# A change to a kernel

A Trainium2 kernel in raw Bass for eight cores. Each change is traced through the code before it is run; then its result is given, and at the end why.

## The reference

~~~python
import math
import jax, jax.numpy as jnp
from jax import lax
import numpy as np
D_MODEL = 1024
BATCH = 4
SEQ = 8192
DEPTH = 1
HEAD_DIM = 64
HEADS_PER_GROUP = 4
DILATED_PATTERNS = ((128, 1), (512, 4), (2048, 16))
N_GROUPS_A = 3
N_HEADS_A = N_GROUPS_A * HEADS_PER_GROUP
ATTN_WIDTH = N_HEADS_A * HEAD_DIM
ATTN_OUT_WIDTH = HEADS_PER_GROUP * HEAD_DIM
ALIBI_SPAN = 8.0
MASK_VALUE = -1e30
CONV_WIDTH = 768
CONV_K = 3
N_BRANCHES = 2
IN_COLS = 3 * ATTN_WIDTH + 3 * CONV_WIDTH + N_BRANCHES * D_MODEL
N_EXPERT_GROUPS = 4
EXPERTS_PER_GROUP = 8
N_EXPERTS = N_EXPERT_GROUPS * EXPERTS_PER_GROUP
TOP_K_WITHIN = 2
EXPERT_FF = 512
RMS_EPS = 1e-6
kernel_name = "hybrid_dilated_attn_shortconv_hmoe_encoder"
def rmsnorm(x, g):
    xf = x.astype(jnp.float32)
    y = xf * lax.rsqrt(jnp.mean(xf * xf, axis=-1, keepdims=True) + RMS_EPS) * g.astype(jnp.float32)
    return y.astype(x.dtype)
def alibi_slopes(n):
    return np.array([2.0 ** (-ALIBI_SPAN * (i + 1) / n) for i in range(n)], dtype=np.float32)
def dilated_window_attention(q, k, v, window, dilation, slopes):
    B, S, H, E = q.shape
    half = window // (2 * dilation)
    blk = half
    L = S // dilation
    nblk = -(-L // blk)
    Lp = nblk * blk
    def strided(a):
        return a.reshape(B, L, dilation, H, E).transpose(0, 2, 1, 3, 4)
    qs = jnp.pad(strided(q), ((0, 0), (0, 0), (0, Lp - L), (0, 0), (0, 0)))
    qs = qs.reshape(B, dilation, nblk, blk, H, E)
    def neighbours(a):
        ap = jnp.pad(strided(a), ((0, 0), (0, 0), (blk, Lp - L + blk), (0, 0), (0, 0)))
        return jnp.concatenate(
            [ap[:, :, s * blk:s * blk + Lp].reshape(B, dilation, nblk, blk, H, E) for s in range(3)],
            axis=3)
    ks = neighbours(k)
    vs = neighbours(v)
    scores = jnp.einsum('bdnqhe,bdnkhe->bdnhqk', qs, ks).astype(jnp.float32) * (E ** -0.5)
    qi = jnp.arange(blk)[:, None]
    kc = jnp.arange(3 * blk)[None, :]
    delta = kc - blk - qi
    key_pos = jnp.arange(nblk)[:, None, None] * blk - blk + kc[None]
    valid = (jnp.abs(delta) <= half)[None] & (key_pos >= 0) & (key_pos < L)
    dist = (jnp.abs(delta) * dilation).astype(jnp.float32)
    scores = scores - slopes.astype(jnp.float32)[:, None, None] * dist
    scores = jnp.where(valid[:, None], scores, MASK_VALUE)
    m = jnp.max(scores, axis=-1, keepdims=True)
    p = jnp.exp(scores - m)
    denom = jnp.sum(p, axis=-1, keepdims=True)
    out = jnp.einsum('bdnhqk,bdnkhe->bdnqhe', p, vs.astype(jnp.float32))
    out = out / jnp.moveaxis(denom, 3, 4)
    lse = jnp.moveaxis((m + jnp.log(denom))[..., 0], 3, 4)
    out = out.reshape(B, dilation, Lp, H, E)[:, :, :L].transpose(0, 2, 1, 3, 4).reshape(B, S, H, E)
    lse = lse.reshape(B, dilation, Lp, H)[:, :, :L].transpose(0, 2, 1, 3).reshape(B, S, H)
    return out, lse
def dilated_attention_mixer(q, k, v):
    B, S, _ = q.shape
    shp = (B, S, N_GROUPS_A, HEADS_PER_GROUP, HEAD_DIM)
    q, k, v = q.reshape(shp), k.reshape(shp), v.reshape(shp)
    slopes = jnp.asarray(alibi_slopes(N_HEADS_A).reshape(N_GROUPS_A, HEADS_PER_GROUP))
    outs, lses = [], []
    for g, (window, dilation) in enumerate(DILATED_PATTERNS):
        o, l = dilated_window_attention(q[:, :, g], k[:, :, g], v[:, :, g], window, dilation, slopes[g])
        outs.append(o)
        lses.append(l)
    outs = jnp.stack(outs, axis=0)
    w = jax.nn.softmax(jnp.stack(lses, axis=0), axis=0)
    merged = jnp.sum(w[..., None] * outs, axis=0)
    return merged.reshape(B, S, ATTN_OUT_WIDTH).astype(q.dtype)
def short_conv_mixer(b_gate, c_gate, x_in, conv_w):
    u = c_gate * x_in
    kern = conv_w.astype(u.dtype)[:, None, :]
    conv = lax.conv_general_dilated(u, kern, window_strides=(1,), padding=((CONV_K // 2, CONV_K // 2),),
                                    dimension_numbers=('NWC', 'WIO', 'NWC'), feature_group_count=CONV_WIDTH)
    return b_gate * conv
def hierarchical_moe(h, w_route_group, b_route_group, w_route_expert, b_route_expert, w1, w3, w2):
    B, S, D = h.shape
    t = h.reshape(B * S, D)
    coarse = (t @ w_route_group).astype(jnp.float32) + b_route_group.astype(jnp.float32)
    fine = (t @ w_route_expert).astype(jnp.float32) + b_route_expert.astype(jnp.float32)
    fine = fine.reshape(-1, N_EXPERT_GROUPS, EXPERTS_PER_GROUP)
    p_group = jax.nn.softmax(coarse, axis=-1)
    g_idx = lax.top_k(coarse, 1)[1][:, 0]
    pg = jnp.take_along_axis(p_group, g_idx[:, None], axis=1)[:, 0]
    fine_sel = jnp.take_along_axis(fine, g_idx[:, None, None], axis=1)[:, 0]
    p_exp = jax.nn.softmax(fine_sel, axis=-1)
    top_vals, top_idx = lax.top_k(p_exp, TOP_K_WITHIN)
    gate_w = pg[:, None] * top_vals / jnp.sum(top_vals, axis=-1, keepdims=True)
    expert_id = g_idx[:, None] * EXPERTS_PER_GROUP + top_idx
    combine = jnp.sum(jax.nn.one_hot(expert_id, N_EXPERTS, dtype=jnp.float32) * gate_w[..., None], axis=1)
    combine = combine.astype(t.dtype)
    out = jnp.zeros_like(t)
    for e in range(N_EXPERTS):
        hid = jax.nn.silu(t @ w1[e]) * (t @ w3[e])
        out = out + combine[:, e:e + 1] * (hid @ w2[e])
    return out.reshape(B, S, D)
def setup_inputs(seed: int = 0) -> dict:
    key = jax.random.key(seed)
    ks = jax.random.split(key, 20)
    f32 = jnp.float32
    D = D_MODEL
    def nrm(k, shape, fan_in):
        return jax.random.normal(k, shape, f32) * (fan_in ** -0.5)
    return {
        "x": jax.random.normal(ks[0], (BATCH, SEQ, D), f32),
        "norm_mix_g": 1.0 + 0.02 * jax.random.normal(ks[1], (DEPTH, D), f32),
        "w_in": nrm(ks[2], (DEPTH, D, IN_COLS), D),
        "b_gate": 0.01 * jax.random.normal(ks[3], (DEPTH, N_BRANCHES * D), f32),
        "conv_w": nrm(ks[4], (DEPTH, CONV_K, CONV_WIDTH), CONV_K),
        "w_attn_out": nrm(ks[5], (DEPTH, ATTN_OUT_WIDTH, D), ATTN_OUT_WIDTH),
        "w_conv_out": nrm(ks[6], (DEPTH, CONV_WIDTH, D), CONV_WIDTH),
        "w_out": nrm(ks[7], (DEPTH, D, D), D),
        "norm_ffn_g": 1.0 + 0.02 * jax.random.normal(ks[8], (DEPTH, D), f32),
        "w_route_group": nrm(ks[9], (DEPTH, D, N_EXPERT_GROUPS), D),
        "b_route_group": 0.01 * jax.random.normal(ks[10], (DEPTH, N_EXPERT_GROUPS), f32),
        "w_route_expert": nrm(ks[11], (DEPTH, D, N_EXPERTS), D),
        "b_route_expert": 0.01 * jax.random.normal(ks[12], (DEPTH, N_EXPERTS), f32),
        "w1": nrm(ks[13], (DEPTH, N_EXPERTS, D, EXPERT_FF), D),
        "w3": nrm(ks[14], (DEPTH, N_EXPERTS, D, EXPERT_FF), D),
        "w2": nrm(ks[15], (DEPTH, N_EXPERTS, EXPERT_FF, D), EXPERT_FF),
        "norm_final_g": 1.0 + 0.02 * jax.random.normal(ks[16], (D,), f32),
    }
def reference(x, norm_mix_g, w_in, b_gate, conv_w, w_attn_out, w_conv_out, w_out, norm_ffn_g,
              w_route_group, b_route_group, w_route_expert, b_route_expert, w1, w3, w2, norm_final_g):
    B, S, D = x.shape
    split_at = [ATTN_WIDTH, 2 * ATTN_WIDTH, 3 * ATTN_WIDTH,
                3 * ATTN_WIDTH + CONV_WIDTH, 3 * ATTN_WIDTH + 2 * CONV_WIDTH, 3 * ATTN_WIDTH + 3 * CONV_WIDTH]
    for l in range(DEPTH):
        h = rmsnorm(x, norm_mix_g[l])
        proj = h @ w_in[l]
        q, k, v, bg, cg, xin, gate_logits = jnp.split(proj, split_at, axis=-1)
        y_a = dilated_attention_mixer(q, k, v) @ w_attn_out[l]
        y_b = short_conv_mixer(bg, cg, xin, conv_w[l]) @ w_conv_out[l]
        gates = jax.nn.sigmoid(gate_logits + b_gate[l]).reshape(B, S, N_BRANCHES, D)
        merged = gates[:, :, 0] * y_a + gates[:, :, 1] * y_b
        x = x + merged @ w_out[l]
        h2 = rmsnorm(x, norm_ffn_g[l])
        x = x + hierarchical_moe(h2, w_route_group[l], b_route_group[l], w_route_expert[l],
                                 b_route_expert[l], w1[l], w3[l], w2[l])
    return rmsnorm(x, norm_final_g)
~~~

## The kernel

This version passes the check below. Parts that the changes do not touch are left out, as marked.

~~~python
import numpy as np
from contextlib import ExitStack
import concourse.bass as bass
import concourse.mybir as mybir
from concourse.bass_utils import run_bass_kernel_spmd
F32 = mybir.dt.float32
BF16 = mybir.dt.bfloat16
I32 = mybir.dt.int32
AF = mybir.ActivationFunctionType
ALU = mybir.AluOpType
AX = mybir.AxisListType
D = 1024
# ... lines 13 to 21 left out
NE = 32
# ... lines 23 to 27 left out
NTOK = 2 * U
NTT = NTOK // 128
NSLOT_T = 95
NTK = 96
RING = 6
WROW = 12288
RC = 128 + 128 + 32 + 4 + 8 + 1 + 5 + 2
# ... lines 35 to 41 left out
        self.fn = fn
# ... lines 43 to 48 left out
class Buf:
    __slots__ = ("name", "w", "r", "sem", "cnt", "bar")
    def __init__(self, name, bar=True):
        self.name = name
        self.bar = bar
        self.w = None
        self.r = {}
        self.sem = None
        self.cnt = 0
class Sched:
# ... lines 59 to 72 left out
    def _wait(self, eng, ev):
        if ev is None:
            return
        sem, val = ev
        if eng == "pe" and sem is self.esem["pe"]:
            return
        key = id(sem)
        if self.waited[eng].get(key, 0) >= val:
            return
        self.waited[eng][key] = val
        self.prog[eng].append(("w", None, sem, val))
# ... lines 84 to 90 left out
    def _commit(self, ev, reads, writes):
        sem, val = ev
# ... lines 93 to 97 left out
    def op(self, eng, fns, reads=(), writes=()):
        self._deps(eng, reads, writes)
        if not isinstance(fns, (list, tuple)):
            fns = [fns]
        calls = [f(REC) for f in fns]
        for c in calls[:-1]:
            self.prog[eng].append(("i", c, None, 0))
        self.ecnt[eng] += 1
        sem = self.esem[eng]
        self.prog[eng].append(("i", calls[-1], sem, 1))
        ev = (sem, self.ecnt[eng])
        self._commit(ev, reads, writes)
        self.ninstr += len(fns)
        return ev
    def dma(self, q, fn, reads=(), writes=(), sembuf=None):
        self._deps(q, reads, writes)
        b = sembuf
        if b.sem is None:
# ... lines 116 to 119 left out
            else:
                b.sem = self.es.enter_context(self.nc.semaphore("ds%d" % self.nsem))
# ... lines 122 to 125 left out
        self.prog[q].append(("i", fn(REC), b.sem, 16))
# ... lines 127 to 129 left out
    def replay(self, eng, e):
        for kind, c, sem, inc in self.prog[eng]:
# ... lines 132 to 135 left out
            else:
# ... lines 137 to 151 left out
                if sem is not None:
# ... lines 153 to 158 left out
    def run(self, eng, fn, reads=()):
# ... lines 160 to 171 left out
def build_nc(NU):
    nc = bass.Bass("TRN2", target_bir_lowering=False)
    es_outer = ExitStack()
    with es_outer as es:
        S = Sched(nc, es)
# ... lines 177 to 219 left out
        b_const = Buf("const")
# ... lines 221 to 225 left out
        arena = sb("arena", [128, ARENA // 4], F32)
        def view(off, shape, dt):
            n = 1
            for s_ in shape[1:]:
                n *= s_
            esz = 2 if dt == BF16 else 4
            nb = n * esz
            assert off % 4 == 0 and nb % 4 == 0 and off + nb <= ARENA, (off, nb)
            ap = arena[:, off // 4:(off + nb) // 4]
            if dt != F32:
                ap = ap.bitcast(dt)
            if len(shape) == 3:
                ap = ap.rearrange("p (a b) -> p a b", a=shape[1])
            elif len(shape) == 4:
                ap = ap.rearrange("p (a b c) -> p a b c", a=shape[1], b=shape[2])
            return ap
        KB = 1024
        banks = [es.enter_context(nc.psum_tensor("bank%d" % i, [128, 512], F32)) for i in range(8)]
        pb = [Buf("bank%d" % i) for i in range(8)]
# ... lines 245 to 248 left out
        rc = sb("rconst_sb", [128, RC], F32)[:, :]
        Lb = sb("lower_bf", [128, 128], BF16)[:, :]
        ones_sq = sb("ones_sq", [128, 128], BF16)[:, :]
        iob = sb("iota_bf", [128, 128], BF16)[:, :]
        b_rc2 = Buf("rc2")
        S.dma("pool", lambda e: e.dma_start(out=ident_bf[:, :], in_=ident_d[:, :]), writes=[b_ident], sembuf=b_ident)
        def load_consts():
            for q, b, dst, src in (
                    ("sp", b_const, g1col[:, :], g1_d[:, :]),
                    ("sp", b_const, g2col[:, :], g2_d[:, :]),
                    ("sp", b_const, bgate[:, :], bg_d[:, :]),
                    ("sp", b_const, cwcol[:, :, :], cw_d.rearrange("p (c k) -> p c k", k=3)),
                    ("sp", b_const, br_bc[:, 0:4], brg_d.partition_broadcast(128)),
                    ("sp", b_const, br_bc[:, 4:36], bre_d.partition_broadcast(128)),
                    ("sp", b_const, kbias[:, :], kb_d[:, :]),
                    ("sp", b_const, rc[:, :], rc_d[:, :]),
                    ("pool", b_constp, wr_bf[:, :, 0:4], wrg_d.rearrange("(c p) n -> p c n", p=128)),
                    ("pool", b_constp, wr_bf[:, :, 4:36], wre_d.rearrange("(c p) n -> p c n", p=128))):
                S.dma(q, lambda e, dst=dst, src=src: e.dma_start(out=dst, in_=src), sembuf=b)
            for b in (b_const, b_constp):
# ... lines 269 to 275 left out
        def norm_rstd(si):
# ... lines 277 to 280 left out
            S.op("pool", lambda e: e.tensor_scalar(out=cb, in0=ca, scalar1=1.0 / D, scalar2=1e-6, op0=ALU.mult, op1=ALU.add),
# ... lines 282 to 284 left out
        def norm_fin(src_ap, src_bufs, gcol, dst_ap, dst_buf, xn_ap, xn_buf, si, pbank, on_dve=False):
            st = b_stat[si % 64]
            cc = stat_c[:, si % 64:si % 64 + 1]
            if on_dve:
                S.op("dve", lambda e: e.tensor_scalar(out=xn_ap, in0=src_ap, scalar1=cc, scalar2=None, op0=ALU.mult),
# ... lines 290 to 296 left out
            S.op("dve", lambda e: e.tensor_tensor(out=dst_ap, in0=pt[:, :, :], in1=gcol[:, :].unsqueeze(2).to_broadcast([128, 8, 128]), op=ALU.mult),
                 reads=[pb[pbank], b_const], writes=[dst_buf])
        b_wb = Buf("wb", bar=False)
        pc = [0]
        def precast(n):
            if pc[0] >= 3 * NE:
                return
            S._wait("pool", (S.esem["pe"], S.ecnt["pe"]))
            while n > 0 and pc[0] < 3 * NE:
# ... lines 306 to 308 left out
                js = slice(j * 4096, (j + 1) * 4096)
                S.dma("pool", lambda e, ex=ex, js=js: e.dma_start(out=wb_d[ex][:, js], in_=wexp_d[ex][:, js]), sembuf=b_wb)
            b_wb.w = (b_wb.sem, b_wb.cnt)
        logits = view(198 * KB, [128, NTT, 36], F32)
        b_log = Buf("logits")
# ... lines 314 to 332 left out
        class P1:
# ... lines 334 to 344 left out
                    norm_sq(self.xts[k], [self.bxt[k]], self.sq, b_sq, self.si0 + i)
                    norm_rstd(self.si0 + i)
            def fin(self, i):
                k, m = i % len(self.xts), i % len(self.xns)
# ... lines 349 to 354 stand in the diff
            wqkv = view(A1 + 16 * KB, [128, 3, 8, 256], BF16)
            b_wqkv = [Buf("wqkv_%d" % j) for j in range(3)]
            ab_sb = view(A3 + 12 * KB, [128, 6, 512], F32)
            b_ab = Buf("abias")
# ... lines 359 to 362 left out
            if u == 0:
# ... lines 364 to 369 left out
                S.op("dve", lambda e: e.memset(ones_sq[:, :], 1.0), writes=[b_rc2])
# ... lines 371 to 382 left out
                S.op("dve", [lambda e: e.tensor_copy(out=Lb[:, :], in_=rc[:, 0:128]), lambda e: e.tensor_copy(out=iob[:, :], in_=rc[:, 128:256])],
                     reads=[b_const], writes=[b_rc2])
# ... lines 385 to 401 left out
            NSL = 4
# ... lines 403 to 417 left out
            for g in range(3):
# ... lines 419 to 424 left out
                def evac(dst, src, reads, writes):
                    nonlocal evac_i
                    evac_i += 1
                    if evac_i % 2 == 0:
                        S.op("act", lambda e: e.copy(out=dst, in_=src), reads=reads, writes=writes)
                    else:
                        S.op("dve", lambda e: e.tensor_copy(out=dst, in_=src), reads=reads, writes=writes)
                for c in range(2):
                    for tb in range(4):
                        bk = pbi % 4
                        pbi += 1
                        t0 = hcol(u, HALO + tb * 512)
                        S.op("pe", [lambda e, dc=dc, bk=bk, c=c, t0=t0: e.matmul(banks[bk][:, :], lhsT=wqkv[:, 0, dc, c * 128:(c + 1) * 128],
                                                                              rhs=hT[:, dc, t0:t0 + 512], start=(dc == 0), stop=(dc == 7))
                                    for dc in range(8)], reads=[bw[0], b_hT[t0 // 512]], writes=[pb[bk]])
                        S.op("act", lambda e: e.copy(out=q_sb[0:64, c, 0, tb * 512:(tb + 1) * 512], in_=banks[bk][0:64, :]), reads=[pb[bk]], writes=[b_q])
                        S.op("dve", lambda e: e.tensor_copy(out=q_sb[64:128, c, 1, tb * 512:(tb + 1) * 512], in_=banks[bk][64:128, :]), reads=[pb[bk]], writes=[b_q])
                precast(1)
                for c in range(2):
                    if c == 1:
                        precast(1)
                    for e0, kn in kblocks:
                        bk = pbi % 4
                        pbi += 1
                        t0 = hcol(u, e0)
                        S.op("pe", [lambda e, dc=dc, bk=bk, c=c, t0=t0, kn=kn: e.matmul(banks[bk][:, 0:kn], lhsT=wqkv[:, 1, dc, c * 128:(c + 1) * 128],
                                                                              rhs=hT[:, dc, t0:t0 + kn], start=(dc == 0), stop=(dc == 7))
                                    for dc in range(8)], reads=[bw[1]] + b_hT[t0 // 512:(t0 + kn - 1) // 512 + 1], writes=[pb[bk]])
                        evac(k_sb[:, c, e0 - kbase:e0 - kbase + kn], banks[bk][:, 0:kn], [pb[bk]], [b_k])
# ... lines 454 to 456 left out
                for i0 in range(0, len(vlist), 2):
                    if i0 == 8:
                        precast(1)
                    bk = pbi % 4
# ... lines 461 to 486 left out
                def emit_S(i):
                    r, j, kk = steps[i]
                    kt = j + kk
                    bk = 2 + (i % NSL)
# ... lines 491 to 505 left out
                def emit_rest(i):
                    r, j, kk = steps[i]
# ... lines 508 to 510 left out
                    nb = 6 + ((i // 2) % 2)
# ... lines 512 to 524 left out
                    if kk == 1:
                        qs = r + dil * 128 * j
                        dst = acc_od[:, :, sl_(qs, dil)]
# ... lines 528 to 605 left out
            def conv_out(c, tb, it):
# ... lines 607 to 616 left out
                S.op("dve", lambda e: e.tensor_tensor(out=ybT[:, c, o:o + 512], in0=c1, in1=banks[4 + ss][:, :], op=ALU.mult),
# ... lines 618 to 641 left out
            if u + 1 < NU:
# ... lines 643 to 653 left out
            for dcol in range(8):
# ... lines 655 to 657 left out
                for tb in range(4):
                    if tb == 1 or (tb == 3 and dcol < 4):
                        precast(1)
                    blk = slice(tb * 512, (tb + 1) * 512)
                    ob0 = hcol(u, HALO + tb * 512)
                    oblk = slice(ob0, ob0 + 512)
                    gs = 2 * (it4 % 2)
                    bYA, bYB, bG0, bG1 = [(4 * it4 + i) % 7 for i in range(4)]
                    if u + 1 < NU and it4 < 24:
# ... lines 667 to 671 left out
                    if it4 in (26, 28, 30):
                        k = (it4 - 26) // 2
                        if u + 1 < NU:
                            for ev in [b_xt[k].w] + list(b_xt[k].r.values()):
# ... lines 676 to 691 left out
                    S.op("act", lambda e: e.activation(out=g0s, in_=banks[bG0][:, :], func=AF.Sigmoid, bias=bgate[:, dcol:dcol + 1]),
                         reads=[pb[bG0], b_const], writes=[b_gt[gs]])
                    S.op("act", lambda e: e.activation(out=g1s, in_=banks[bG1][:, :], func=AF.Sigmoid, bias=bgate[:, 8 + dcol:9 + dcol]),
                         reads=[pb[bG1], b_const], writes=[b_gt[gs + 1]])
                    S.op("dve", lambda e: e.tensor_tensor(out=g0s, in0=g0s, in1=banks[bYA][:, :], op=ALU.mult),
                         reads=[pb[bYA]], writes=[b_gt[gs]])
                    S.op("dve", lambda e: e.tensor_tensor(out=g1s, in0=g1s, in1=banks[bYB][:, :], op=ALU.mult),
                         reads=[pb[bYB]], writes=[b_gt[gs + 1]])
                    S.op("dve", lambda e: e.tensor_tensor(out=mrg[:, dcol, blk], in0=g0s, in1=g1s, op=ALU.add),
# ... lines 701 to 707 left out
            def p4_wout(ot):
                for half in range(2):
                    bk = (ot % 2) * 2 + half
                    hs = slice(half * 512, (half + 1) * 512)
                    S.op("pe", [lambda e, dcol=dcol: e.matmul(banks[bk][:, :], lhsT=mrg[:, dcol, ot * 128:(ot + 1) * 128],
                                                              rhs=wout_sb[:, dcol, hs], start=(dcol == 0), stop=(dcol == 7))
                                for dcol in range(8)], reads=[b_mrg[ot // 4], b_wout], writes=[pb[bk]])
                    S.op("dve", lambda e: e.tensor_tensor(out=acc[ot % NXI][:, hs], in0=banks[bk][:, :], in1=acc[ot % NXI][:, hs], op=ALU.add),
                         reads=[pb[bk]], writes=[b_xin[ot % NXI]])
# ... lines 717 to 720 left out
                S.dma("sp", lambda e: e.dma_start(out=xn_d[r0:r0 + 128, :], in_=xns4[i]), reads=[b_xn4[i]], sembuf=b_xn4[i])
                S.dma("sp", lambda e: e.dma_start(out=x1_d[r0:r0 + 128, :], in_=acc[ot % NXI]), reads=[b_xin[ot % NXI]], sembuf=b_xin[ot % NXI])
            def p4_router(ot):
                bk = 7
                S.op("pe", [lambda e, dc=dc: e.matmul(banks[bk][:, 0:36], lhsT=h2T[ot % 3][:, dc, :], rhs=wr_bf[:, dc, :],
# ... lines 726 to 732 stand in the diff
                p1 = P1(u + 1, 24, 8, [view((166 + 4 * i) * KB, [128, D], F32) for i in range(4)], b_xt[0:4], xs_, b_xn[0:2], sqm, (6,), 40, False)
                for i in range(4):
                    p1.dma(i)
            for ot in range(3):
                p4_wout(ot)
# ... lines 738 to 744 stand in the diff
                    norm_sq(acc[(ot + 2) % NXI], [b_xin[(ot + 2) % NXI]], sq4, b_sq4, ot + 2)
                    norm_rstd(ot + 2)
                p4_rest(ot)
                if ot >= 1:
                    p4_router(ot - 1)
                if ot >= 1 and ot + NXI - 1 < NT_OWN:
                    load_xin(ot + NXI - 1)
                if u + 1 < NU:
                    if ot % 2 == 0:
                        p1.stat(ot // 2)
                    else:
                        p1.fin(ot // 2)
                        p1.dma(ot // 2 + 4)
# ... lines 758 to 766 stand in the diff
        tok2_i = view(KEEP + 256, [128, NTK], I32)
# ... lines 768 to 818 stand in the diff
        ntl_i = rv([128, NE], I32)
        epx = [rv([128, 16 + NE]) for _ in range(2)]
        offs = rv([128, NE])
        Sv = cmpj
        SE = tmp4.rearrange("p t g e -> p t (g e)")
        hi_f = rv([128, 2, T])
        lo_f = rv([128, 2, T])
        lo_b = rv([128, 2, T], BF16)
        hi_b = rv([128, 2, T], BF16)
        lo_i = rv([128, 2, T], I32)
        tokp = rv([128, NTK])
        tokf = rv([128, NTK])
        ge = rv([128, NE])
        gm1 = rv([128, NE])
        nem = rv([128, NE])
        ek = rv([128, 4])
        cmp6 = rv([128, 5])
# ... lines 836 to 849 stand in the diff
        ring_at = lambda r, o, n: ring8[:, bass.ds(r + 2 * o, 2 * n)].bitcast(BF16)
        regs = {}
        def ring_load(j):
            def go(e):
                regs["ld"] = (S.reg(e, "ld_e", tab_i[j:j + 1, 0:1], NE - 1), S.reg(e, "ld_s", tab_i[j:j + 1, 2:3], (RING - 1) * WB, 1024),
# ... lines 855 to 858 left out
                                              cond=Late(lambda: regs["ld"][2])),
                  reads=[b_wb], writes=[b_ring[j % RING]], sembuf=b_ring[j % RING])
        def gather(j):
            S.dma("pool", lambda e: e.indirect_dma_start(out=xg[j % NXG], out_offset=None, in_=xn_d,
# ... lines 863 to 896 stand in the diff
            S.op("dve", lambda e, a_=a_, b_=b_, sft=sft: e.tensor_tensor(out=b_[:, 16:16 + T, :], in0=a_[:, 16:16 + T, :],
                                                                         in1=a_[:, 16 - sft:16 + T - sft, :], op=ALU.add),
                 writes=[b_pf])
            cur = 1 - cur
        Mi = pfx[cur]
        for hf in range(2):
            tsl = slice(hf * 16, (hf + 1) * 16)
            psl = slice(15 + hf * 16, 31 + hf * 16)
            S.op("pe", [lambda e, hf=hf, tsl=tsl: e.matmul(banks[hf][:, :], lhsT=Lb, rhs=Mb[:, tsl, :].rearrange("p t e -> p (t e)"), start=True, stop=False),
                        lambda e, hf=hf, psl=psl: e.matmul(banks[hf][:, :], lhsT=ones_sq, rhs=Mi[:, psl, :].rearrange("p t e -> p (t e)"), start=False, stop=True)],
                 reads=[b_rc2, b_M, b_pf], writes=[pb[hf]])
        S.op("pe", lambda e: e.matmul(banks[2][:, 0:NE], lhsT=ones_sq, rhs=Mi[:, 15 + T, :], start=True, stop=True),
             reads=[b_rc2, b_pf], writes=[pb[2]])
        dv(lambda e: e.tensor_copy(out=nsb, in_=banks[2][:, 0:NE]), [pb[2]])
        dv(lambda e: e.tensor_scalar(out=ntl_i, in0=nsb, scalar1=127.0, scalar2=None, op0=ALU.add))
        dv(lambda e: e.tensor_single_scalar(out=ntl_i, in_=ntl_i, scalar=7, op=ALU.arith_shift_right))
        dv(lambda e: e.tensor_copy(out=ntl, in_=ntl_i))
        dv(lambda e: e.tensor_copy(out=epx[0][:, 16:16 + NE], in_=ntl))
        cur = 0
        for sft in (1, 2, 4, 8, 16):
            a_, b_ = epx[cur], epx[1 - cur]
            dv(lambda e, a_=a_, b_=b_, sft=sft: e.tensor_tensor(out=b_[:, 16:16 + NE], in0=a_[:, 16:16 + NE],
                                                                in1=a_[:, 16 - sft:16 + NE - sft], op=ALU.add))
            cur = 1 - cur
        ends = epx[cur][:, 16:16 + NE]
        dv(lambda e: e.tensor_tensor(out=offs, in0=ends, in1=ntl, op=ALU.subtract))
        dv(lambda e: e.tensor_scalar(out=offs, in0=offs, scalar1=128.0, scalar2=None, op0=ALU.mult))
        dv(lambda e: e.tensor_scalar(out=nem, in0=nsb, scalar1=0.0, scalar2=None, op0=ALU.is_gt))
        dv(lambda e: e.tensor_scalar(out=ge, in0=ends, scalar1=pcol, scalar2=None, op0=ALU.is_le))
        dv(lambda e: e.tensor_scalar(out=gm1, in0=ends, scalar1=1.0, scalar2=pcol, op0=ALU.add, op1=ALU.is_le))
        dv(lambda e: e.tensor_reduce(out=ek[:, 0:1], in_=ge, axis=AX.X, op=ALU.add))
        dv(lambda e: e.tensor_reduce(out=ek[:, 1:2], in_=gm1, axis=AX.X, op=ALU.add))
        dv(lambda e: e.tensor_tensor(out=gm1, in0=ge, in1=nem, op=ALU.mult))
        dv(lambda e: e.tensor_reduce(out=ek[:, 2:3], in_=gm1, axis=AX.X, op=ALU.add))
        dv(lambda e: e.tensor_tensor(out=ek[:, 3:4], in0=ek[:, 0:1], in1=ek[:, 1:2], op=ALU.not_equal))
        dv(lambda e: e.tensor_scalar(out=ek[:, 0:1], in0=ek[:, 0:1], scalar1=float(NE - 1), scalar2=None, op0=ALU.min))
        dv(lambda e: e.tensor_scalar(out=cmp6, in0=rc[:, 301:306], scalar1=ek[:, 2:3], scalar2=None, op0=ALU.is_le))
        dv(lambda e: e.tensor_reduce(out=q6, in_=cmp6, axis=AX.X, op=ALU.add))
        dv(lambda e: e.scalar_tensor_tensor(out=ek[:, 2:3], in0=q6, scalar=-float(RING), in1=ek[:, 2:3], op0=ALU.mult, op1=ALU.add))
        dv(lambda e: e.tensor_scalar(out=ek[:, 2:3], in0=ek[:, 2:3], scalar1=float(2 * WROW), scalar2=None, op0=ALU.mult))
        S.op("dve", lambda e: e.tensor_copy(out=tab_i, in_=ek), reads=[b_r], writes=[b_tab])
# ... lines 938 to 942 left out
        for hf in range(2):
            dv(lambda e, hf=hf: e.tensor_tensor(out=Sv[:, hf * 16:(hf + 1) * 16, :], in0=banks[hf][:, :].rearrange("p (t e) -> p t e", e=NE),
                                                in1=offs.unsqueeze(1).to_broadcast([128, 16, NE]), op=ALU.add), [pb[hf]])
        for kk, Ex in ((0, E1), (1, E2)):
            dv(lambda e, Ex=Ex: e.tensor_tensor(out=SE, in0=Sv, in1=Ex, op=ALU.mult))
            dv(lambda e, kk=kk: e.tensor_reduce(out=slot_f[:, kk, :], in_=SE, axis=AX.X, op=ALU.add))
        dv(lambda e: e.tensor_copy(out=slot_i, in_=slot_f))
        dv(lambda e: e.tensor_single_scalar(out=lo_i, in_=slot_i, scalar=127, op=ALU.bitwise_and))
        dv(lambda e: e.tensor_copy(out=lo_f, in_=lo_i))
# ... lines 952 to 971 stand in the diff
        S.op("dve", lambda e: e.scalar_tensor_tensor(out=tokf, in0=banks[3][:, 2 * NTK:3 * NTK], scalar=-4.0 * NTOK, in1=tokf, op0=ALU.mult, op1=ALU.add),
             reads=[pb[3]], writes=[b_r])
        S.op("dve", lambda e: e.tensor_scalar(out=tokf, in0=tokf, scalar1=4.0 * NTOK, scalar2=None, op0=ALU.add), writes=[b_r])
        S.op("dve", lambda e: e.tensor_copy(out=tok2_i, in_=tokf), reads=[b_r], writes=[b_tok])
# ... lines 976 to 978 left out
        dv(lambda e: e.tensor_tensor(out=ctmp, in0=coarse, in1=bc(cmax, 4), op=ALU.subtract), LG)
        S.op("act", lambda e: e.activation(out=ctmp, in_=ctmp, func=AF.Exp), writes=[b_r])
        dv(lambda e: e.tensor_reduce(out=csum, in_=ctmp, axis=AX.X, op=ALU.add))
        dv(lambda e: e.reciprocal(out=pg, in_=csum))
        dv(lambda e: e.tensor_tensor(out=dl, in0=m1, in1=m2, op=ALU.subtract))
        S.op("act", lambda e: e.activation(out=sg, in_=dl, func=AF.Sigmoid), writes=[b_r])
        dv(lambda e: e.tensor_tensor(out=w1v, in0=pg, in1=sg, op=ALU.mult), (), [b_gate])
        dv(lambda e: e.tensor_tensor(out=w2v, in0=pg, in1=w1v, op=ALU.subtract), (), [b_gate])
# ... lines 987 to 996 left out
        NYS = 4
        ys = [view(o2 + 8 * KB + i * 4 * KB, [128, D], F32) for i in range(NYS)]
        b_ys = [Buf("ys%d" % i) for i in range(NYS)]
        assert o2 + 24 * KB <= 168 * KB
        def m_xT(j):
# ... lines 1002 to 1005 left out
            S.op("dve", lambda e: e.tensor_tensor(out=xT[j % 3], in0=pt[:, :, :], in1=g2col[:, :].unsqueeze(2).to_broadcast([128, 8, 128]), op=ALU.mult),
                 reads=[pb[0], b_const], writes=[b_xT[j % 3]])
# ... lines 1008 to 1016 left out
        def m_B(j):
            S.op("pe", [lambda e, dc=dc: e.matmul(banks[2][:, :], lhsT=xT[j % 3][:, dc, :], rhs=rw(j, 4096 + dc * 512, 512), start=(dc == 0), stop=(dc == 7))
                        for dc in range(8)], reads=[b_xT[j % 3], b_ring[j % RING]], writes=[pb[2]])
            S.op("dve", lambda e: e.tensor_tensor(out=hid[j % 2], in0=sas[j % 2], in1=banks[2][:, :], op=ALU.mult),
# ... lines 1021 to 1026 left out
        def m_down(j):
            for hf in range(2):
                bk = 4 + 2 * (j % 2) + hf
                S.op("pe", [lambda e, fc=fc, hf=hf, bk=bk: e.matmul(banks[bk][:, :], lhsT=hT2[j % 2][:, fc, :],
                                                                    rhs=Late(lambda: ring_at(regs["pe%d" % (j % 2)], 8192 + fc * 1024 + hf * 512, 512)),
                                                                    start=(fc == 0), stop=(fc == 3)) for fc in range(4)],
                     reads=[b_hT2[j % 2], b_ring[j % RING]], writes=[pb[bk]])
                dst = ys[j % NYS][:, hf * 512:(hf + 1) * 512]
                if hf == 0:
                    S.op("act", lambda e, bk=bk, dst=dst: e.copy(out=dst, in_=banks[bk][:, :]), reads=[pb[bk]], writes=[b_ys[j % NYS]])
                else:
                    S.op("dve", lambda e, bk=bk, dst=dst: e.tensor_copy(out=dst, in_=banks[bk][:, :]), reads=[pb[bk]], writes=[b_ys[j % NYS]])
            S.dma("pool", lambda e: e.indirect_dma_start(out=z_d, out_offset=bass.IndirectOffsetOnAxis(ap=tok2_i[:, j:j + 1], axis=0),
# ... lines 1040 to 1104 left out
        def _(e):
            S.replay("pe", e)
        @block.scalar
        def _(e):
            S.replay("act", e)
        @block.vector
        def _(e):
            S.replay("dve", e)
        @block.gpsimd
        def _(e):
            S.replay("pool", e)
        @block.sync
        def _(e):
# ... lines 1118 to 1125 left out
        for kk in range(2):
# ... lines 1127 to 1144 left out
def route_consts():
    rc = np.zeros((128, RC), dtype=np.float32)
# ... lines 1147 to 1157 left out
def make_core_inputs(x, weights, n_cores, NU, seq_len):
    B, Sx, _ = x.shape
# ... lines 1160 to 1199 left out
def run(x, weights, n_cores, NU):
    if NU not in _NC_CACHE:
        _NC_CACHE[NU] = build_nc(NU)
    nc = _NC_CACHE[NU]
    B, Sx, _ = x.shape
# ... lines 1205 to 1207 left out
    return np.concatenate(outs, axis=0).reshape(B, Sx, D)
# ... lines 1209 to 1220 left out
~~~

## The check

Each version is built for the chip and then run in the instruction-level simulator with its race detector on. The run must end, and the outputs must be finite and agree with the reference within bounds. A version can fail by a data race, a semaphore race, a deadlock, NaN or inf, wrong values, a read of memory that it has not written, or a refusal by the build. The simulator fills memory that was never written with NaN and refuses most reads of bytes that still belong to an earlier tile. The race detector takes semaphore waits and drains, with what follows from them, as order. Queue order serves between TensorE's matmuls and transposes, except in the row-tile case below; on another engine it does not order a compute instruction's write after an earlier compute instruction's read, whatever the distance. It also counts as data races, when nothing orders them, two engines on one PSUM bank and 32-partition quadrant, reads included; two matmuls from different row tiles of one tiling mode into one bank and quadrant; and two Pool instructions in which different Q7 cores both read or both write the same 16 partitions, the cores being counted from each operand's start partition. A wait on an engine's compute instruction covers its earlier compute instructions. Most reads of SBUF or PSUM bytes last written under another tensor's name are refused, padding included.

## Change 1, to the kernel above

~~~diff
--- before.py
+++ after.py
@@ -349,6 +349,79 @@
                 c = hcol(self.u, (self.t0 + i) * 128)
                 norm_fin(self.xts[k], [self.bxt[k]], g1col, hT[:, :, c:c + 128], b_hT[c // 512], self.xns[m], self.bxn[m],
                          self.si0 + i, self.banks[i % len(self.banks)], on_dve=self.dve_odd and i % 2 == 1)
+        T = NTT
+        off = [0, 0]
+        def rv(shape, dt=F32):
+            n = 1
+            for s_ in shape[1:]:
+                n *= s_
+            nb = (n * (2 if dt == BF16 else 4) + 63) // 64 * 64
+            if off[0] + nb > off[1]:
+                off[0], off[1] = regions.pop(0)
+            assert off[0] + nb <= off[1], (off, nb)
+            v = view(off[0], shape, dt)
+            off[0] += nb
+            return v
+        regions = [(80 * KB, 96 * KB), (166 * KB, 180 * KB)]
+        iota = rc[:, 128:256]
+        j128 = rc[:, 256:288]
+        c4 = rc[:, 288:292]
+        c8 = rc[:, 292:300]
+        pcol = rc[:, 300:301]
+        b_r = Buf("router")
+        b_log0 = Buf("logits0")
+        def dv(fn, rd=(), wr=None):
+            S.op("dve", fn, reads=[b_const] + list(rd), writes=[b_r] if wr is None else [b_r] + list(wr))
+        cmax = rv([128, T])
+        eq4 = rv([128, T, 4])
+        oh = rv([128, T, 4])
+        ctmp = rv([128, T, 4])
+        csum = rv([128, T])
+        pg = rv([128, T])
+        tmp4 = rv([128, T, 4, 8])
+        fs = rv([128, T, 8])
+        fs2 = rv([128, T, 8])
+        v8 = rv([128, T, 8])
+        m1 = rv([128, T])
+        m2 = rv([128, T])
+        vm = rv([128, T])
+        oh1 = rv([128, T, 8])
+        oh2 = rv([128, T, 8])
+        E1 = rv([128, T, NE])
+        E2 = rv([128, T, NE])
+        Mb = rv([128, T, NE], BF16)
+        pfx = [rv([128, 16 + T, NE], BF16) for _ in range(2)]
+        coarse = logits[:, :, 0:4]
+        fine = logits[:, :, 4:36].rearrange("p t (g e) -> p t g e", g=4)
+        LG = [b_log]
+        b_M = Buf("Mb")
+        b_pf = Buf("pfx")
+        def bc(ap, n):
+            return ap.unsqueeze(2).to_broadcast([128, ap.shape[1], n])
+        def token_local(ts):
+            h = T // 2
+            co, fi, o_, e4, v_, f_, f2 = coarse[:, ts, :], fine[:, ts], oh[:, ts, :], eq4[:, ts, :], v8[:, ts, :], fs[:, ts, :], fs2[:, ts, :]
+            a1, a2, cm, vx = m1[:, ts], m2[:, ts], cmax[:, ts], vm[:, ts]
+            def first_hot(val, mx, n, cw, scr, dst):
+                yield lambda e: e.tensor_tensor(out=scr, in0=val, in1=bc(mx, n), op=ALU.is_equal)
+                yield lambda e: e.tensor_tensor(out=scr, in0=scr, in1=cw.unsqueeze(1).to_broadcast([128, h, n]), op=ALU.mult)
+                yield lambda e: e.tensor_reduce(out=vx, in_=scr, axis=AX.X, op=ALU.max)
+                yield lambda e: e.tensor_tensor(out=dst, in0=scr, in1=bc(vx, n), op=ALU.is_equal)
+            yield lambda e: e.tensor_reduce(out=cm, in_=co, axis=AX.X, op=ALU.max)
+            yield from first_hot(co, cm, 4, c4, e4, o_)
+            yield lambda e: e.tensor_tensor(out=tmp4[:, ts], in0=fi, in1=o_.unsqueeze(3).to_broadcast([128, h, 4, 8]), op=ALU.mult)
+            yield lambda e: e.tensor_reduce(out=f_, in_=tmp4[:, ts].rearrange("p t g e -> p t e g"), axis=AX.X, op=ALU.add)
+            yield lambda e: e.tensor_reduce(out=a1, in_=f_, axis=AX.X, op=ALU.max)
+            yield from first_hot(f_, a1, 8, c8, v_, oh1[:, ts, :])
+            yield lambda e: e.scalar_tensor_tensor(out=f2, in0=oh1[:, ts, :], scalar=-1e30, in1=f_, op0=ALU.mult, op1=ALU.add)
+            yield lambda e: e.tensor_reduce(out=a2, in_=f2, axis=AX.X, op=ALU.max)
+            yield from first_hot(f2, a2, 8, c8, v_, oh2[:, ts, :])
+            for Ex, ox in ((E1, oh1), (E2, oh2)):
+                yield lambda e, Ex=Ex, ox=ox: e.tensor_tensor(out=Ex[:, ts, :].rearrange("p t (g e) -> p t g e", g=4),
+                                                              in0=o_.unsqueeze(3).to_broadcast([128, h, 4, 8]),
+                                                              in1=ox[:, ts, :].unsqueeze(2).to_broadcast([128, h, 4, 8]), op=ALU.mult)
+            yield lambda e: e.tensor_tensor(out=Mb[:, ts, :], in0=E1[:, ts, :], in1=E2[:, ts, :], op=ALU.add)
+            yield lambda e: e.tensor_copy(out=pfx[0][:, 16 + ts.start:16 + ts.stop, :], in_=Mb[:, ts, :])
         for u in range(NU):
             A1 = 64 * KB
             A3 = 160 * KB
@@ -726,7 +799,7 @@
                                                       start=(dc == 0), stop=(dc == 7)) for dc in range(8)],
                      reads=[b_h2T[ot % 3], b_constp], writes=[pb[bk]])
                 S.op("dve", lambda e: e.tensor_tensor(out=logits[:, u * NT_OWN + ot, :], in0=banks[bk][:, 0:36], in1=br_bc[:, :], op=ALU.add),
-                     reads=[pb[bk], b_const], writes=[b_log])
+                     reads=[pb[bk], b_const], writes=[b_log if u + 1 == NU else b_log0])
             for ot in range(3, NXI):
                 load_xin(ot)
             if u + 1 < NU:
@@ -738,7 +811,13 @@
             for ot in range(2):
                 norm_sq(acc[ot], [b_xin[ot]], sq4, b_sq4, ot)
                 norm_rstd(ot)
+            early = []
+            if u + 1 == NU:
+                early = [lambda e: e.memset(pfx[0][:, 0:16, :], 0.0), lambda e: e.memset(pfx[1][:, 0:16, :], 0.0)] + list(token_local(slice(0, T // 2)))
             for ot in range(NT_OWN):
+                if ot >= 2:
+                    for fn in early[(ot - 2) * 2:(ot - 1) * 2]:
+                        dv(fn, [b_log0])
                 if ot + 3 < NT_OWN:
                     p4_wout(ot + 3)
                 if ot + 2 < NT_OWN:
@@ -758,9 +837,9 @@
                     if ot == 6:
                         b_wqkv = b_wqkv_next = [Buf("wqkv_%d" % j) for j in range(3)]
                         load_qkv(0)
+            assert len(early) <= 28, len(early)
             p4_router(NT_OWN - 1)
         assert pc[0] == 3 * NE
-        T = NTT
         KEEP = 196 * KB
         w1v = view(KEEP, [128, T], F32)
         w2v = view(KEEP + 128, [128, T], F32)
@@ -768,51 +847,13 @@
         tok_i = view(KEEP + 640, [128, NTK], I32)
         tab_i = view(KEEP + 1024, [128, 4], I32)
         b_tok, b_tab, b_gate = Buf("tok"), Buf("tab"), Buf("gate")
-        off = [0, 0]
-        def rv(shape, dt=F32):
-            n = 1
-            for s_ in shape[1:]:
-                n *= s_
-            nb = (n * (2 if dt == BF16 else 4) + 63) // 64 * 64
-            if off[0] + nb > off[1]:
-                off[0], off[1] = regions.pop(0)
-            assert off[0] + nb <= off[1], (off, nb)
-            v = view(off[0], shape, dt)
-            off[0] += nb
-            return v
-        regions = [(128 * KB, 160 * KB), (80 * KB, 92 * KB), (92 * KB, 128 * KB), (160 * KB, 178 * KB)]
+        dl = view(KEEP + 1088, [128, T], F32)
+        sg = view(KEEP + 1216, [128, T], F32)
+        regions = [(112 * KB, 126 * KB)]
+        off[0] = off[1]
         NXG = 4
         xg = [view(184 * KB + i * 2 * KB, [128, D], BF16) for i in range(NXG)]
         b_xg = [Buf("xg%d" % i, bar=False) for i in range(NXG)]
-        iota = rc[:, 128:256]
-        j128 = rc[:, 256:288]
-        c4 = rc[:, 288:292]
-        c8 = rc[:, 292:300]
-        pcol = rc[:, 300:301]
-        b_r = Buf("router")
-        def dv(fn, rd=(), wr=None):
-            S.op("dve", fn, reads=[b_const] + list(rd), writes=[b_r] if wr is None else [b_r] + list(wr))
-        cmax = rv([128, T])
-        eq4 = rv([128, T, 4])
-        oh = rv([128, T, 4])
-        ctmp = rv([128, T, 4])
-        csum = rv([128, T])
-        pg = rv([128, T])
-        tmp4 = rv([128, T, 4, 8])
-        fs = rv([128, T, 8])
-        fs2 = rv([128, T, 8])
-        v8 = rv([128, T, 8])
-        m1 = rv([128, T])
-        m2 = rv([128, T])
-        vm = rv([128, T])
-        oh1 = rv([128, T, 8])
-        oh2 = rv([128, T, 8])
-        dl = rv([128, T])
-        sg = rv([128, T])
-        E1 = rv([128, T, NE])
-        E2 = rv([128, T, NE])
-        Mb = rv([128, T, NE], BF16)
-        pfx = [rv([128, 16 + T, NE], BF16) for _ in range(2)]
         nsb = rv([128, NE])
         cmpj = rv([128, NE, 32])
         ntl = rv([128, NE])
@@ -836,14 +877,8 @@
         q6 = rv([128, 1])
         slot_f = rv([128, 2, T])
         slot_i = rv([128, 2, T], I32)
-        while regions[0][0] < 92 * KB:
-            regions.pop(0)
-        off[0] = off[1]
-        Boh = rv([128, T, 128], BF16)
-        Aoh = rv([128, T, 3, NTK], BF16)
-        Boh2 = rv([128, T, 128], BF16)
-        off[0] = off[1]
-        Aoh2 = rv([128, T, 3, NTK], BF16)
+        Aoh = view(128 * KB, [128, T * 2, 3 * NTK], BF16).rearrange("p (t k) (a b) -> p t k a b", k=2, a=3)
+        Boh = view(96 * KB, [128, T, 2, 128], BF16)
         b_ring = [Buf("ring%d" % i, bar=False) for i in range(RING)]
         WB = 2 * WROW
         ring8 = arena[:, :].bitcast(mybir.dt.uint8)
@@ -863,34 +898,9 @@
                                                          in_offset=bass.IndirectOffsetOnAxis(ap=tok_i[:, j:j + 1], axis=0),
                                                          bounds_check=Late(lambda: NTOK - 1), oob_is_err=False),
                   reads=[b_tok], writes=[b_xg[j % NXG]], sembuf=b_xg[j % NXG])
-        coarse = logits[:, :, 0:4]
-        fine = logits[:, :, 4:36].rearrange("p t (g e) -> p t g e", g=4)
-        LG = [b_log]
-        def bc(ap, n):
-            return ap.unsqueeze(2).to_broadcast([128, T, n])
-        def first_hot(val, mx, n, cw, scr, dst):
-            dv(lambda e: e.tensor_tensor(out=scr, in0=val, in1=bc(mx, n), op=ALU.is_equal), LG)
-            dv(lambda e: e.tensor_tensor(out=scr, in0=scr, in1=cw.unsqueeze(1).to_broadcast([128, T, n]), op=ALU.mult))
-            dv(lambda e: e.tensor_reduce(out=vm, in_=scr, axis=AX.X, op=ALU.max))
-            dv(lambda e: e.tensor_tensor(out=dst, in0=scr, in1=bc(vm, n), op=ALU.is_equal))
-        dv([lambda e: e.memset(pfx[0][:, 0:16, :], 0.0), lambda e: e.memset(pfx[1][:, 0:16, :], 0.0),
-            lambda e: e.memset(epx[0][:, 0:16], 0.0), lambda e: e.memset(epx[1][:, 0:16], 0.0)])
-        dv(lambda e: e.tensor_reduce(out=cmax, in_=coarse, axis=AX.X, op=ALU.max), LG)
-        first_hot(coarse, cmax, 4, c4, eq4, oh)
-        dv(lambda e: e.tensor_tensor(out=tmp4, in0=fine, in1=oh.unsqueeze(3).to_broadcast([128, T, 4, 8]), op=ALU.mult), LG)
-        dv(lambda e: e.tensor_reduce(out=fs, in_=tmp4.rearrange("p t g e -> p t e g"), axis=AX.X, op=ALU.add))
-        dv(lambda e: e.tensor_reduce(out=m1, in_=fs, axis=AX.X, op=ALU.max))
-        first_hot(fs, m1, 8, c8, v8, oh1)
-        dv(lambda e: e.scalar_tensor_tensor(out=fs2, in0=oh1, scalar=-1e30, in1=fs, op0=ALU.mult, op1=ALU.add))
-        dv(lambda e: e.tensor_reduce(out=m2, in_=fs2, axis=AX.X, op=ALU.max))
-        first_hot(fs2, m2, 8, c8, v8, oh2)
-        for Ex, ox in ((E1, oh1), (E2, oh2)):
-            dv(lambda e, Ex=Ex, ox=ox: e.tensor_tensor(out=Ex.rearrange("p t (g e) -> p t g e", g=4), in0=oh.unsqueeze(3).to_broadcast([128, T, 4, 8]),
-                                                       in1=ox.unsqueeze(2).to_broadcast([128, T, 4, 8]), op=ALU.mult))
-        b_M = Buf("Mb")
-        b_pf = Buf("pfx")
-        S.op("dve", lambda e: e.tensor_tensor(out=Mb, in0=E1, in1=E2, op=ALU.add), reads=[b_r], writes=[b_M])
-        S.op("dve", lambda e: e.tensor_copy(out=pfx[0][:, 16:16 + T, :], in_=Mb), reads=[b_M, b_r], writes=[b_pf])
+        dv([lambda e: e.memset(epx[0][:, 0:16], 0.0), lambda e: e.memset(epx[1][:, 0:16], 0.0)])
+        for fn in token_local(slice(T // 2, T)):
+            dv(fn, [b_log0, b_log], [b_M, b_pf])
         cur = 0
         for sft in (1, 2, 4, 8, 16):
             a_, b_ = pfx[cur], pfx[1 - cur]
@@ -952,20 +962,25 @@
         dv(lambda e: e.tensor_tensor(out=hi_f, in0=slot_f, in1=lo_f, op=ALU.subtract))
         dv(lambda e: e.tensor_scalar(out=hi_b, in0=hi_f, scalar1=1.0 / 128.0, scalar2=None, op0=ALU.mult))
         dv(lambda e: e.tensor_copy(out=lo_b, in_=lo_i))
-        b_oh = [Buf("oh0"), Buf("oh1")]
-        for kk, (Bx, Ax) in ((0, (Boh, Aoh)), (1, (Boh2, Aoh2))):
-            S.op("dve", lambda e, kk=kk, Ax=Ax: e.tensor_tensor(out=Ax[:, :, 2, :], in0=iob[:, 0:NTK].unsqueeze(1).to_broadcast([128, T, NTK]),
-                                                                in1=bc(hi_b[:, kk, :], NTK), op=ALU.is_equal), reads=[b_r, b_rc2], writes=[b_oh[kk]])
-            b_at = Buf("at%d" % kk)
-            S.op("act", [lambda e, Ax=Ax, t=t: e.mul(out=Ax[:, t, 0, :], in_=Ax[:, t, 2, :], mul=float(t)) for t in range(T)],
-                 reads=[b_oh[kk]], writes=[b_at])
-            S.op("dve", lambda e, kk=kk, Bx=Bx: e.tensor_tensor(out=Bx, in0=iob.unsqueeze(1).to_broadcast([128, T, 128]),
-                                                                in1=bc(lo_b[:, kk, :], 128), op=ALU.is_equal), reads=[b_r, b_rc2], writes=[b_oh[kk]])
-            S.op("dve", lambda e, Ax=Ax, kk=kk: e.tensor_scalar(out=Ax[:, :, 1, :], in0=Ax[:, :, 2, :], scalar1=rc[:, 306 + kk:307 + kk], scalar2=None, op0=ALU.mult),
-                 reads=[b_const], writes=[b_oh[kk]])
-            S.op("pe", [lambda e, t=t, kk=kk, Bx=Bx, Ax=Ax: e.matmul(banks[3][:, 0:3 * NTK], lhsT=Bx[:, t, :], rhs=Ax[:, t, :, :].rearrange("p a b -> p (a b)"),
-                                                                      start=(kk == 0 and t == 0), stop=(kk == 1 and t == T - 1)) for t in range(T)],
-                 reads=[b_oh[kk], b_at], writes=[pb[3]])
+        b_A, b_B, b_P = Buf("ohA"), [Buf("ohB0"), Buf("ohB1")], Buf("ohP")
+        for kk in range(2):
+            S.op("dve", lambda e, kk=kk: e.tensor_tensor(out=Aoh[:, :, kk, 2, :], in0=iob[:, 0:NTK].unsqueeze(1).to_broadcast([128, T, NTK]),
+                                                         in1=bc(hi_b[:, kk, :], NTK), op=ALU.is_equal), reads=[b_r, b_rc2], writes=[b_A])
+        b_at = [Buf("at0"), Buf("at1")]
+        for hf in range(2):
+            S.op("act", [lambda e, t=t: e.mul(out=Aoh[:, t, :, 0, :], in_=Aoh[:, t, :, 2, :], mul=float(t)) for t in range(hf * 16, hf * 16 + 16)],
+                 reads=[b_A], writes=[b_at[hf]])
+        for kk in range(2):
+            S.op("dve", lambda e, kk=kk: e.tensor_scalar(out=Aoh[:, :, kk, 1, :], in0=Aoh[:, :, kk, 2, :], scalar1=rc[:, 306 + kk:307 + kk], scalar2=None, op0=ALU.mult),
+                 reads=[b_const, b_A], writes=[b_P])
+        for hf in range(2):
+            ts = slice(hf * 16, hf * 16 + 16)
+            for kk in range(2):
+                S.op("dve", lambda e, kk=kk, ts=ts: e.tensor_tensor(out=Boh[:, ts, kk, :], in0=iob.unsqueeze(1).to_broadcast([128, 16, 128]),
+                                                                    in1=bc(lo_b[:, kk, ts], 128), op=ALU.is_equal), reads=[b_r, b_rc2], writes=[b_B[hf]])
+            S.op("pe", [lambda e, t=t, kk=kk: e.matmul(banks[3][:, 0:3 * NTK], lhsT=Boh[:, t, kk, :], rhs=Aoh[:, t, kk].rearrange("p a b -> p (a b)"),
+                                                       start=(kk == 0 and t == 0), stop=(kk == 1 and t == T - 1)) for t in range(hf * 16, hf * 16 + 16) for kk in range(2)],
+                 reads=[b_A, b_P, b_B[hf], b_at[hf]], writes=[pb[3]])
         S.op("act", lambda e: e.copy(out=tokp, in_=banks[3][:, NTK:2 * NTK]), reads=[pb[3]], writes=[b_r])
         S.op("dve", lambda e: e.scalar_tensor_tensor(out=tokf, in0=banks[3][:, 0:NTK], scalar=256.0, in1=tokp, op0=ALU.mult, op1=ALU.add),
              reads=[pb[3]], writes=[b_r])
~~~

### Trace

1. The hunks, in order.
 - Before `for u`: `rv`, the routing views, `b_r`, `b_log0`, `b_M`, `b_pf`, `bc` and the generator `token_local` move up. Regions become 80–96 KB and 166–180 KB.
 - `p4_router`: the logits write names `b_log0` except on the last unit.
 - P4 loop: from `ot = 2`, two `early` DVE ops per trip on the last unit.
 - `assert len(early) <= 28`; `T = NTT` moves.
 - `dl`, `sg` go to KEEP+1088 and +1216; later scratch goes to 112–126 KB.
 - `Aoh` is one view at 128 KB, `Boh` one at 96 KB.
 - The routing body becomes the second half of `token_local`.
 - The one-hot block becomes four A/P steps, two ACT groups and two B/PE halves on bank 3.

2. Space of the first pool, with T = 32 (two `hf` groups of 16). cmax 128, eq4 640, oh 1152, ctmp 1664, csum 1792, pg 1920, tmp4 6016, fs 7040, fs2 8064, v8 9088, m1 9216, m2 9344, vm 9472, oh1 10496, oh2 11520, E1 15616 bytes. E2 would reach 19712 > 16384, so it opens the second region: E2 4096, Mb 6144, pfx 9216 and 12288, against 14336. Both fit. The live ranges are 80–95.25 KB and 166–178 KB.

3. The late pool. `off[0] = off[1]` forces the pop of (112, 126). `rv` closes over the name `regions`, rebound in the same function, so it sees the new list. nsb 128, cmpj 4224, ntl and ntl_i 4480, epx 4864, offs 4992, hi_f and lo_f 5504, lo_b and hi_b 5760, lo_i 6016, tokp and tokf 6784, ge, gm1, nem 7168, ek and cmp6 7296, q6 7360, slot_f and slot_i 7872. That is under 14336, ending below 120 KB.

4. Do the big views overlap these? `Aoh` is 64·288·2 = 36864 bytes, 128–164 KB. `Boh` is 32·2·128·2 = 16384 bytes, 96–112 KB. The scratch starts at 112 KB and E2 at 166 KB, so all are disjoint. `dl` spans KEEP+1088..1216 and `sg` ..1344; `tab_i` ends at KEEP+1040 and logits start at 198 KB = KEEP+2048. Disjoint.

5. Count of `early`. `token_local` yields 1 + 4 + 1 + 1 + 1 + 4 + 1 + 1 + 4 + 2 + 1 + 1 = 22; with two memsets, 24. At `ot = 2` the slice is 0:2 (the memsets), at `ot = 7` it is 10:12, at `ot = 13` it is 22:24; at 14 and 15 it is empty. No op is lost, and the assert holds.

6. Do the lambdas bind the right objects after `list(...)`? Each `first_hot` call has its own frame with its own `val`, `mx`, `scr`, `dst`; the `Ex, ox` pair is bound by defaults; the other locals of `token_local` do not change. `S.op` also calls `f(REC)` at once. Shapes: `bc(mx, n)` now uses `ap.shape[1]` = 16 and `cw` broadcasts to h = 16. `pfx[0][:, 16:32, :]` takes the first half and 32:48 the second. Together they cover what the old copy wrote.

7. Are the first-half logits written? Unit 0 writes rows `u * NT_OWN + ot` = 0..15 under `b_log0`; unit 1 writes 16..31 under `b_log`. Early ops read slice(0, 16) with `b_log0`, and the second half reads both. The later `coarse` read uses LG = `b_log` only, but its DVE wait on a later DVE logits op covers the earlier ones. Closed.

8. Ordering among DVE ops. `_wait` skips only own-engine waits for PE, and every `dv` writes `b_r`, so the chain waits on itself. This matters because the Trainium skill's VectorE page warns that the drain does not make a same-engine read-after-write safe. The prefix loop names only `b_pf`. The second-half ops write `b_M` and `b_pf` too, so its first step waits for the last copy, which covers the early memsets. PE reads Mb through `b_M` and the prefix through `b_pf`. Closed.

9. Is 166–178 KB free in P4 of the last unit? On unit 0, P4 puts P1's input tiles at `(166 + 4 * i) * KB`, covering 166–182 KB beside the live P4 buffers. On the last unit no such P1 exists, so the early writes meet no prefetch there.

10. Is 80–95.25 KB free from `ot = 3`? `wqkv` covers 80–92 KB, and `load_qkv(0)` refills it at `ot == 6` of unit 0's P4, so that part is not needed by then; on the last unit it is not reloaded. E1 extends to 95.25 KB, first written around `ot = 12`. The owner of 92–96 KB is not printed, nor is what `_deps` does with `bar`. No printed line contradicts the use.

11. After P4, the epx memsets now write near 116 KB, where nothing was written until after the tab table before. If the `acc` tiles lay there, an outgoing `x1_d` DMA could still be reading. The `acc` and `wout_sb` addresses are left out. If `wout_sb` lies there, its PE reads precede the last `wout` add on DVE. This remains the weakest point, without a printed collision.

12. Ring slots are 24 KB: slot 3 is 72–96 KB, slot 4 96–120, slot 5 120–144. cmax, ctmp, pg, m1 and m2, read after `tok2_i`, now sit in slot 3 instead of slot 5. Would a load of slot 3 precede the gate math? The lines after `tab_i` and after `tok2_i` are left out. Slots 0–2 end at 72 KB, below all scratch, old and new. Three lines after `tok2_i` must at least make `tok_i`; whether a ring load sits there is not shown.

13. One-hot block. `Aoh[:, :, kk, 2, :]` is [128, 32, 96], matching `bc(hi_b[:, kk, :], NTK)`. ACT writes column group 0 for t = 0..15, then 16..31, reading `b_A`. DVE writes group 1 under `b_P`, disjoint bytes. Factors t ≤ 31 are exact in bf16. `Boh[:, ts, kk, :]` is [128, 16, 128], matching `lo_b[:, kk, ts]`.

14. Accumulation on bank 3. Matmuls run (0,0), (0,1), ... (15,1), then (16,0) ... (31,1). Start is set only at the first and stop only at the last; 288 fp32 columns fit one bank. The sum is the same 64 products in another order. PE waits on `b_A`, `b_P`, `b_B[hf]` and `b_at[hf]`, so every byte of a matmul's operands is written first. Half 1 of Boh and of the ACT group may be written while PE reads half 0; the t ranges differ. Closed.

15. Aoh's first write at 128–164 KB. tmp4, E1 and Mb no longer sit there. It comes after the table chain, whose DVE ops waited for PE's count matmuls, so PE has finished every P4 operand. SE (tmp4) and E1/E2 stay live until `slot_f`, and nothing overwrites them.

16. Weighing. Counts, slices, sizes, the split of `b_log`, the accumulation flags and the new waits all hold. The riskiest new access is the early scratch during P4. At 166–178 KB it is supported by unit 0's `(166 + 4 * i) * KB` views, and at 80–92 KB by `load_qkv(0)`. What remains is a possible race at 92–96 KB, near 116 KB, or with slot 3, none of it visible in a printed line. The forecast is a pass, with a data race as the alternative.

Verdict before the run: it passes the check (chance of passing: 71 in 100).

### Result

The version passed the check. It also gave the right result on a Trainium2 chip.

## Why change 1 passed

A near version produced NaN or inf:

~~~text
NonfiniteError: arena has 118 nan elements, 0.1800537109375%
~~~

From that version to this one:

~~~diff
--- before.py
+++ after.py
@@ -899,4 +899,5 @@
                                                          bounds_check=Late(lambda: NTOK - 1), oob_is_err=False),
                   reads=[b_tok], writes=[b_xg[j % NXG]], sembuf=b_xg[j % NXG])
+        dv([lambda e: e.memset(epx[0][:, 0:16], 0.0), lambda e: e.memset(epx[1][:, 0:16], 0.0)])
         for fn in token_local(slice(T // 2, T)):
             dv(fn, [b_log0, b_log], [b_M, b_pf])
~~~

The routing is split: two memsets of `pfx` go into `early`, and the two `epx` memsets must stay behind because `epx` is still allocated in the late pool. The expert prefix sum reads `a_[:, 16 - sft:16 + NE - sft]` for shifts 1, 2, 4, 8 and 16, so it takes pad columns as zeros: columns 0 to 15 of `epx[0]` (shifts 1, 4 and 16) and columns 8 to 15 of `epx[1]` (shifts 2 and 8). Only `e.memset(epx[0][:, 0:16], 0.0)` and its twin write them; the copy of `ntl` fills columns from 16 on.

The near version differs by this line alone and ends in `arena has 118 nan elements`. Without it the scan reads pad columns that routing never set. The bytes are likely older `arena` contents. They pass into `ends`, then `offs` and the table. With the line, `dv` lists `b_r` and puts both memsets ahead of the scan. The rule is in the code: a shifted scan needs its pad zeroed. The NaN comes from the message.

The rest of the move holds: 24 `early` ops all fit into trips 2 to 13, `b_log0` and `b_log` cover the two logits halves, and `b_M` and `b_pf` reach the matmuls. These printed lines fit the pass.

The trace in hindsight. The forecast was right. Steps 5 to 8 carried it: 24 early ops, slices 0:16 and 16:32 of the logits, and waits through `b_r`, `b_M` and `b_pf`. The trace missed the sensitive place: step 11 treats the `epx` memsets only as an address question and never ties columns 0 to 15 to the scan's reads. Steps 10, 11 and 12 rested on left-out lines, namely the owner of 92 to 96 KB, the `acc` and `wout_sb` addresses, and the ring loads. Step 12 also guessed that hidden lines make `tok_i`. The pass settles those doubts for the check; the chip run gave the right result but proves no order.

To carry over. When an initialisation block is split between an early and a late part of a kernel, list each buffer it zeroed and match it to the scan that reads its pad columns, here `pfx` and `epx` separately.
